# A change to a kernel

A Trainium2 kernel in Tile for eight cores. Each change is traced through the code before it is run; then its result is given, and at the end why.

## The inputs

From the reference program:

~~~python
D_MODEL = 1024
BATCH = 1
SEQ = 1024
DEPTH = 2
GRID_W = 64
CTX_LEN = 256
D_MIX = D_MODEL
HEAD_DIM = 64
ATT_W = D_MIX // 2
N_HEADS = ATT_W // HEAD_DIM
N_KV_HEADS = 2
GQA_GROUP = N_HEADS // N_KV_HEADS
KV_W = N_KV_HEADS * HEAD_DIM
CONV_W = D_MIX // 4
FOUR_W = D_MIX - ATT_W - CONV_W
FOUR_HEADS = 4
FOUR_HEAD_DIM = FOUR_W // FOUR_HEADS
CONV_K = 31
WINDOW = 128
BLOCK = 128
ROPE_BASE = 10000.0
EPS = 1e-6
NEG_INF = -1e30
SPLITS = (ATT_W, KV_W, KV_W, ATT_W, CONV_W, CONV_W, CONV_W, FOUR_W, FOUR_W)
IN_W = ATT_W + 2 * KV_W + ATT_W + 3 * CONV_W + 2 * FOUR_W
kernel_name = 'hybrid_conv_fourier_swa_diffusion_block'
_drawn_inputs = setup_float32
def setup_float32(seed: int = 0) -> dict:
    key = jax.random.key(0)
    ks = jax.random.split(key, 20)
    f32 = jnp.float32
    nrm = lambda k, shp, s: jax.random.normal(k, shp, f32) * s
    return {
        'x': nrm(ks[0], (BATCH, SEQ, D_MODEL), 1.0),
        'c': nrm(ks[1], (BATCH, D_MODEL), 1.0),
        'ctx': nrm(ks[2], (BATCH, CTX_LEN, D_MODEL), 1.0),
        'c_ctx': nrm(ks[3], (D_MODEL,), 1.0),
        'w_ada': nrm(ks[4], (DEPTH, D_MODEL, 3 * D_MODEL), 0.5 * D_MODEL ** -0.5),
        'b_ada': nrm(ks[5], (DEPTH, 3 * D_MODEL), 0.02),
        'norm_g': 1.0 + nrm(ks[6], (DEPTH, D_MODEL), 0.02),
        'w_in': nrm(ks[7], (DEPTH, D_MODEL, IN_W), D_MODEL ** -0.5),
        'attn_sink': nrm(ks[8], (DEPTH, N_HEADS), 0.5),
        'conv_w': nrm(ks[9], (DEPTH, CONV_K, CONV_W), CONV_K ** -0.5),
        'conv_b': nrm(ks[10], (DEPTH, CONV_W), 0.02),
        'conv_ln_g': 1.0 + nrm(ks[11], (DEPTH, CONV_W), 0.02),
        'conv_ln_b': nrm(ks[12], (DEPTH, CONV_W), 0.02),
        'w_four': nrm(ks[13], (DEPTH, FOUR_W, FOUR_W), FOUR_W ** -0.5),
        'b_four': nrm(ks[14], (DEPTH, FOUR_W), 0.02),
        'w_out': nrm(ks[15], (DEPTH, D_MIX, D_MODEL), D_MIX ** -0.5),
        'final_g': 1.0 + nrm(ks[16], (D_MODEL,), 0.02),
    }
def setup_float32(seed=0):
    import zlib
    import numpy as np
    out = dict(_drawn_inputs(seed))
    spreads = {}
    factors = {'ctx': 4.338,
     'b_ada': 4.798,
     'norm_g': 8.0,
     'attn_sink': 8.0,
     'conv_b': 8.0,
     'conv_ln_g': 8.0,
     'conv_ln_b': 8.0,
     'b_four': 8.0,
     'final_g': 2.86}
    for name, (base, spread) in spreads.items():
        noise = np.random.default_rng([zlib.crc32(name.encode()), seed]).standard_normal(out[name].shape)
        drawn = base * np.exp(spread * noise) if base else spread * noise
        out[name] = __import__('jax').numpy.asarray(drawn.astype(out[name].dtype))
    for name, factor in factors.items():
        out[name] = (out[name] * factor).astype(out[name].dtype)
    return out
def setup_inputs():
    return {k: jnp.asarray(v).astype(jnp.bfloat16) for k, v in setup_float32(0).items()}
~~~

## The kernel

This version passes the check below. Parts that the changes do not touch are left out, as marked.

~~~python
from types import SimpleNamespace
import numpy as np
import ml_dtypes
import concourse.bass as bass
import concourse.tile as tile
from concourse import mybir
BF = mybir.dt.bfloat16
F32 = mybir.dt.float32
HF = mybir.dt.float16
I32 = mybir.dt.int32
A = mybir.AluOpType
AF = mybir.ActivationFunctionType
AX = mybir.AxisListType
ALL = ("core_a", "core_b", "hbm")
GROUPS = [list(range(8))]
EPS = 1e-6
NEG = -1e30
SWAP = [i ^ 16 for i in range(32)]
def input_shard_spec():
    return {
        "x": (None, ALL, None),
        "ctx": (None, ALL, None),
        "w_ada": (None, None, ALL),
    }
def _bf(a):
    return np.ascontiguousarray(a).astype(ml_dtypes.bfloat16)
def _tables():
    rope = np.zeros((8, 128, 256), np.float64)
    core = np.zeros((8, 128, 642), np.float64)
    dft = np.zeros((8, 128, 1024 + 2 * 64), np.float64)
    i = np.arange(128)
    for r in range(8):
        mp = np.where(i[None, :] >= i[:, None], 0.0, NEG)
        mn = np.where(i[None, :] <= i[:, None], 0.0, NEG)
        if r == 0:
            mp = np.full((128, 128), NEG)
        if r == 7:
            mn = np.full((128, 128), NEG)
        core[r, :, 0:128] = mp
        core[r, :, 256:384] = mn
        n = 128 * r + i
        pos = np.stack([n // 64, n % 64])
        fr = 10000.0 ** (-np.arange(16) / 16.0)
        for p in range(128):
            ax = (p % 64) // 32
            hf = (p % 32) // 16
            ang = pos[ax] * fr[p % 16]
            rope[r, p, 0:128] = np.cos(ang)
            rope[r, p, 128:256] = np.sin(ang) * (-1.0 if hf == 0 else 1.0)
        core[r, :, 640] = 0.0 if r == 0 else 1.0
        core[r, :, 641] = 0.0 if r == 7 else 1.0
        nn = 128 * np.arange(4)[None, :] + i[:, None]
        for e in range(2):
            mm = 128 * r + 2 * np.arange(64) + e
            th = 2 * np.pi * ((nn[:, :, None] * mm[None, None, :]) % 1024) / 1024.0
            dft[r, :, 512 * e:512 * e + 512] = np.concatenate([np.cos(th), np.sin(th)], 2).reshape(128, 512) / 32.0
        cr = (32 * (i // 16) + 2 * (i % 16))[:, None] + np.arange(2)[None, :]
        m = 32 * r + np.arange(32)
        th = 2 * np.pi * ((cr[:, :, None] * m[None, None, :]) % 256) / 256.0
        dft[r, :, 1024:] = np.concatenate([np.cos(th), np.sin(th)], 2).reshape(128, 128) / 16.0
    const = np.zeros((128, 5 * 128 + 35), np.float64)
    const[:, 0:128] = np.eye(128)
    d = np.arange(64)
    th = 2 * np.pi * ((d[:, None] * d[None, :]) % 64) / 64.0
    for h in range(2):
        s = slice(64 * h, 64 * h + 64)
        const[s, 128 + 64 * h:192 + 64 * h] = np.cos(th) / 8.0
        const[s, 256 + 64 * h:320 + 64 * h] = -np.sin(th) / 8.0
    const[:, 384:512] = np.eye(128) - 1 / 256.0
    for g in range(4):
        const[g, 512 + 32 * g:544 + 32 * g] = 1.0
    const[i, 640 + i % 32] = 0.5
    for j, e in enumerate((EPS * 1024, EPS, EPS / 4)):
        hi = float(np.float32(ml_dtypes.bfloat16(e)))
        const[0, 672 + j] = hi
# ... lines 76 to 102 stand in the diff
    V, S, G, T = nc.vector, nc.scalar, nc.gpsimd, nc.tensor
    tcore, trope, tdft, tconst = _tables()
    D_core = nc.inline_tensor(tcore, name="tabcore")
    D_rope = nc.inline_tensor(trope, name="tabrope")
    D_dft = nc.inline_tensor(tdft, name="tabdft")
    D_const = nc.inline_tensor(tconst, name="tabconst")
    w_in, w_out, w_ada, w_four = ins["w_in"], ins["w_out"], ins["w_ada"], ins["w_four"]
    ET = mybir.EngineType
    from contextlib import ExitStack
    with ExitStack() as es:
        P = es.enter_context(tc.sbuf_pool(name="sb", bufs=1))
        PSF = es.enter_context(tc.psum_pool(name="psf", bufs=7))
        PSO = es.enter_context(tc.psum_pool(name="pso", bufs=1))
        es.enter_context(tc.manual_schedule(engines={ET.PE, ET.DVE, ET.Activation, ET.SP, ET.Pool}))
        def sb(shape, dt, name, bufs=1, tag=None):
            return P.tile(shape, dt, name=name, tag=tag or name, bufs=bufs)
        def bank(dt=F32):
            return PSF.tile([128, 512 if dt == F32 else 1024], dt, name="bk", tag="bk")
        pid_v = nc.vector.partition_id()
        prev_v = (pid_v + 7) % 8
        next_v = (pid_v + 1) % 8
        chain = []
        def after(inst, prev):
            tc.add_manual_dep(getattr(inst, "ins", inst), getattr(prev, "ins", prev).name, mybir.DependencyInfo(
                mybir.DependencyClass.Sync, mybir.DependencyReason.DATA), reason="dma window")
        def wload(dst, src, window=4):
            d = nc.sync.dma_start(dst, src)
            if len(chain) >= window:
                after(d, chain[-window])
            chain.append(d)
            return d
        cv = sb([16, 128], BF, "cv")
        nc.scalar.dma_start(cv[0:8, :], ins["c"][:, :].rearrange("o (k p) -> (o k) p", p=128))
        nc.scalar.dma_start(cv[8:16, :], ins["c_ctx"][:].rearrange("(k p) -> k p", p=128))
        const = sb([128, 675], BF, "const")
        nc.sync.dma_start(const[:, 0:128], D_const[:, 0:128])
        nc.gpsimd.dma_start(const[:, 128:675], D_const[:, 128:675])
        xr = sb([128, 1024], BF, "xr")
        nc.sync.dma_start(xr[:], ins["x"][0])
        cr = sb([32, 1024], BF, "cr")
        nc.scalar.dma_start(cr[:], ins["ctx"][0])
        wada = []
        def load_ada(l):
            t = sb([128, 8, 384], BF, f"wada{l}", tag="wada")
            for h in range(4):
                wload(t[:, 2 * h:2 * h + 2, :], w_ada[l, 256 * h:256 * h + 256, :].rearrange("(k p) c -> p k c", p=128))
            wada.append(t)
        load_ada(0)
        vecs = {}
        late = []
        VO = {}
        o = 0
        for i, names in enumerate(((("b_ada", 48), ("norm_g", 16)),
                                   (("conv_b", 4), ("conv_ln_g", 4), ("conv_ln_b", 4), ("b_four", 4), ("final_g", 8)))):
            vecs[i] = sb([sum(s for _, s in names), 128], BF, f"vec{i}")
            r = 0
            for nm, shp in names:
                def ld(nm=nm, shp=shp, r=r, i=i):
                    src = ins[nm][:] if nm == "final_g" else ins[nm][:, :].flatten()
                    nc.gpsimd.dma_start(vecs[i][r:r + shp, :], src.rearrange("(k p) -> k p", p=128))
                if i == 0:
                    ld()
                else:
                    late.append(ld)
                VO[nm] = o
                o += shp
                r += shp
        cw = sb([128, 128], BF, "cw")
        V.memset(cw[:], 0.0)
        core = sb([128, 642], BF, "core")
        rope = sb([128, 256], F32, "rope")
        dft = sb([128, 1152], HF, "dft")
        pid_s = nc.sync.partition_id()
        CH = dict(kv=(512, 768), cb=(1536, 1792), ca=(1280, 1536), fu=(2048, 2304), q=(0, 512),
                  ga=(768, 1280), gc=(1792, 2048), gf=(2304, 2560))
        W = [{}, {}]
        WO = [None, None]
        wf = [None, None]
        def load_in(l, names, upto=8):
            first = None
            rest = []
            for nm in names:
                a, b = CH[nm]
                t = sb([128, 8, b - a], BF, f"w_{nm}{l}", tag=f"w_{nm}")
# ... lines 187 to 197 left out
        def load_out(l):
            t = sb([128, 8, 1024], BF, f"wo{l}")
# ... lines 200 to 204 left out
        load_in(0, ["kv", "fu"])
# ... lines 206 to 208 left out
        cen = const[:, 384:512]
        mask32 = const[:, 640:672]
        ones = sb([128, 128], BF, "ones")
# ... lines 212 to 215 left out
        o256 = sb([128, 128], BF, "o256")
        V.memset(o256[:], 1.0 / 256)
        n256 = sb([128, 128], BF, "n256")
# ... lines 219 to 224 left out
        pt = bank(BF)
# ... lines 226 to 234 left out
        sqj = sb([128, 512], BF, "sqj", tag="sq")
        sqk = sb([128, 512], BF, "sqk", tag="eo")
# ... lines 237 to 242 left out
        def ada_part(l):
            pa = bank()
            for k in range(8):
                for j in range(3):
                    if l == 0 and k == 6 and j == 0:
                        warm_pe(2)
                    T.matmul(pa[:, 2 * j:2 * j + 2], wada[l][:, k, 128 * j:128 * j + 128], cs[:, k, :],
                             start=(k == 0 and j == 0), stop=(k == 7), skip_group_check=True)
            am = sb([128, 6], F32, f"am{l}")
            am_inst.append(V.tensor_scalar(am[:], pa[:, 0:6], 0.5, None, op0=A.mult))
            return am
        def open_cc(outs, n):
            cm = tc.collective(replica_groups=GROUPS, shared_outs=[o_[:] for o_ in outs], sems=n)
# ... lines 256 to 268 left out
        def gather(cc, i, pairs):
            inc = 0
            for dst, src, pat, kw in pairs:
                inc += cc.remote_dma_broadcast_einops(dst[:], src[:], remote_sem=cc.sems[i], repeat=pat, **kw)
            cc.wait_inc(cc.sems[i], inc, acquire=[p[0][:] for p in pairs])
        ROWS = "R p f -> S p R f"
        CROWS = ("R (p b) f -> S (R p) b f", dict(sizes=dict(b=2, p=16)))
        epr = sb([2, 3, 160], BF, "epr")
# ... lines 277 to 293 left out
        ag, evA, evB, evc, evK, evF, (cm, cc) = receive_buffers(0)
        sk1 = sb([1, 16], BF, "sk1")
        nc.gpsimd.dma_start(sk1[:], ins["attn_sink"][:, :].flatten().rearrange("(o f) -> o f", o=1))
        sk4 = sb([4, 4], BF, "sk4")
        with nc.allow_non_contiguous_dma("tiny"):
            nc.gpsimd.dma_start(sk4[:], ins["attn_sink"][:, :].rearrange("l (v g) -> g (l v)", g=4))
        for ld in late:
# ... lines 301 to 303 left out
        gather(cc, 0, [(ag, am, ROWS, {})])
# ... lines 305 to 310 left out
        gate_first = load_in(0, ["cb", "ca"])
        after(gate_first, am_inst[0])
        nc.sync.dma_start(rope[:], D_rope[bass.ds(pid_s, 1), :, :].rearrange("a p f -> p (a f)"))
# ... lines 314 to 321 left out
        for nm, rows, c, tag in (("x", 128, 0, "kr"), ("c", 32, 1, "mark")):
            d = dxc[nm] = sb([128, 2, rows], BF, f"d_{nm}", tag=tag)
# ... lines 324 to 328 left out
        for h in range(2):
            px = bank(BF)
# ... lines 331 to 349 left out
        def ada_vectors(l, ag):
            ad = sb([128, 24, 2], F32, f"ada{l}")
# ... lines 352 to 358 left out
        cwt = sb([128, 128], BF, "cwt")
# ... lines 360 to 362 left out
        def late_pe():
            lb.extend([bank(BF), bank()])
# ... lines 365 to 368 left out
        def late_dve():
# ... lines 370 to 373 left out
            g0 = VO["conv_ln_g"]
            V.tensor_scalar(lnp[:, 0:4], vt[:, g0:g0 + 4], 0.1875, None, op0=A.mult)
            V.tensor_scalar(lnp[:, 4:8], vt[:, g0 + 4:g0 + 8], 0.5, None, op0=A.mult)
        gt0 = ada_vectors(0, ag)
# ... lines 378 to 380 left out
        def taps_table(l):
            d = sb([128, 64, 32], BF, f"dg{l}", tag="dg")
# ... lines 383 to 387 left out
        n = SimpleNamespace(ag=ag, ev={0: SimpleNamespace(A=evA, B=evB, c=evc, F=evF)}, cm=cm, cc=cc, XT=XT, xm=xm, gt0=gt0, sent=None)
        pending, twins = {}, {}
        for l in range(2):
# ... lines 391 to 425 left out
            if c0:
# ... lines 427 to 446 left out
                @step("v.xmc")
                def _():
                    V.tensor_tensor(n.xm[:, :, 128:160], xnp[2][:, 0:256].rearrange("p (k n) -> p k n", k=8), bc(SC[l]), op=A.mult)
                @step("v.hxc", "gv")
                def _(E):
                    E.tensor_tensor(hx[:, :, 128:160], n.xm[:, :, 128:160], bc(SH[l]), op=A.add)
                @step("g.xmd", "gv")
                def _(E):
                    E.tensor_tensor(n.xm[:, :, 128:160], n.xm[:, :, 128:160], bc(SH[l]), op=A.add)
                @step("v.hlc", "vg")
                def _(E):
                    E.tensor_tensor(n.hl[:, :, 128:160], n.xm[:, :, 128:160], hx[:, :, 128:160], op=A.subtract)
            else:
                n.xn = sb([128, 8, 128], F32, "xn1", tag="xn")
                HS = [hx]
                for i_ in range(4):
                    @step(f"v.xn{i_}", "vg")
                    def _(E, i=i_):
                        E.tensor_tensor(n.xn[:, 2 * i:2 * i + 2, :], n.xs[:, 2 * i:2 * i + 2, :], n.R[:, 0:128].unsqueeze(1).broadcast_to([128, 2, 128]), op=A.mult)
# ... lines 466 to 472 left out
                @step("v.gt1")
                def _():
                    n.gt1()
            def vrow(k):
                T.matmul(n.pv[:, 0:128], hx[:, k, 0:128], w["kv"][:, k, 128:256], start=(k == 0), stop=(k == 7), skip_group_check=True)
            def frow(k):
                T.matmul(n.pf[:, 0:256], hx[:, k, 0:128], w["fu"][:, k, :], start=(k == 0), stop=(k == 7), skip_group_check=True)
            if c0:
                @step("p.vf")
# ... lines 482 to 491 left out
                @step("p.kl")
# ... lines 493 to 495 left out
            else:
                @step("p.fu")
# ... lines 498 to 509 left out
            def _():
                if c0:
                    S.copy(exA[:, oV:oV + 128], n.pv[:, 0:128])
                else:
                    V.scalar_tensor_tensor(exA[:, oV:oV + 128], n.pkv[:, 128:256], n.R[:, 128:129], n.bv[:], op0=A.mult, op1=A.add)
            @step("v.k")
            def _():
                ksw = sb([128, 128], F32, "ksw")
                kc = sb([128, 128], F32, "kc")
                if c0:
                    pk = n.pk
                    V.stream_shuffle(ksw[:], pk[:, 0:128], SWAP)
                    V.tensor_tensor(kc[:], pk[:, 0:128], rope[:, 0:128], op=A.mult)
                    V.tensor_tensor(ksw[:], ksw[:], rope[:, 128:256], op=A.mult)
                    V.tensor_tensor(kc[:], kc[:], ksw[:], op=A.add)
                    V.tensor_copy(exA[:, 0:128], kc[:])
                    V.tensor_tensor(exA[:, oL:oL + 128], kc[:], exA[:, 0:128], op=A.subtract)
                else:
                    kr = sb([128, 128], F32, "kr")
                    V.tensor_tensor(kr[:], n.pkv[:, 0:128], n.R[:, 0:128], op=A.mult)
                    V.stream_shuffle(ksw[:], kr[:], SWAP)
                    V.scalar_tensor_tensor(kc[:], kr[:], n.bk_[:, 0:1], rope[:, 0:128], op0=A.add, op1=A.mult)
                    V.scalar_tensor_tensor(ksw[:], ksw[:], n.bk_[:, 32:33], rope[:, 128:256], op0=A.add, op1=A.mult)
                    V.tensor_tensor(exA[:, 0:128], kc[:], ksw[:], op=A.add)
            nb = sb([128, 3, wA], HF, f"nb{l}", tag="nb")
            @step("g.A")
            def _():
                gather(n.cc, 1, [(n.ev[l].A, exA, ROWS, {})])
# ... lines 538 to 540 left out
            @step("g.own", "gvs")
            def _(E):
                copy(E, nb[:, 1, :], exA[:])
            tb = sb([128, 2, 160], F32, "tb")
            ub = sb([128, 2, 224], HF, "ub")
            @step("s.tb")
            def _():
                S.activation(tb[:, :, :nr], n.pb[:, 0:2 * nr].rearrange("p (t n) -> p t n", t=2), AF.Tanh, scale=0.5)
            @step("p.ca")
            def _():
                n.pa = bank()
                for t in range(2):
                    for k in range(8):
                        mm(n.pa[:, nr * t:nr * t + nr], w["ca"][:, k, 128 * t:128 * t + 128], hx, k, nr, start=(k == 0 and t == 0), stop=(k == 7))
            @step("v.ub")
            def _():
                pav = n.pa[:, 0:2 * nr].rearrange("p (t n) -> p t n", t=2)
                n.glu = V.scalar_tensor_tensor(ub[:, :, 16:144], tb[:, :, 0:128], 1.0, pav[:, :, 0:128], op0=A.add, op1=A.mult)
                if c0:
                    V.scalar_tensor_tensor(ub[:, :, 176:208], tb[:, :, 128:160], 1.0, pav[:, :, 128:160], op0=A.add, op1=A.mult)
            @step("v.hal", "vgs")
            def _(E):
                hal = exB[:, 0:64 * nx].rearrange("p (e x t n) -> p e t x n", e=2, x=nx, t=2)
                for e, (s0, s1) in enumerate(((16, 176), (128, 192))):
                    for x in range(nx):
                        copy(E, hal[:, e, :, x, :], ub[:, :, (s0, s1)[x]:(s0, s1)[x] + 16])
            @step("s.fu", "sv")
            def _(E):
                copy(E, exF[:], n.pf[:, 0:256])
            if c0:
                cT = sb([128, 96], HF, "cT")
                @step("p.cT")
                def _():
                    n.pvc = bank()
                    for c, wt in enumerate((w["kv"][:, :, 128:256], w["fu"][:, :, 0:128], w["fu"][:, :, 128:256])):
                        for k in range(8):
                            T.matmul(n.pvc[:, 32 * c:32 * c + 32], wt[:, k, :], hx[:, k, 128:160], start=(c == 0 and k == 0), stop=(k == 7), skip_group_check=True)
                @step("s.cT", "sv")
                def _(E):
                    copy(E, cT[:], n.pvc[:, 0:96])
                @step("p.cX")
                def _():
                    n.pcx = bank(HF)
                    for c in range(3):
                        T.transpose(n.pcx[0:32, 128 * c:128 * c + 128], cT[:, 32 * c:32 * c + 32], id16[:])
                @step("v.kc")
# ... lines 587 to 590 left out
                @step("s.vc", "sv")
                def _(E):
                    copy(E, exc[:], n.pcx[0:32, 0:384])
            @step("g.B")
            def _():
                gather(n.cc, 2, [(n.ev[l].B, exB, ROWS, {})] + ([(n.ev[l].c, exc, *CROWS)] if c0 else []))
                mark = sb([1, 1], F32, f"mark{l}" if l else "mark")
                n.sent = G.memset(mark[:], 0.0)
            @step("g.F")
            def _():
                gather(n.cc, 3 + l, [(n.ev[l].F, exF, ROWS, {})])
# ... lines 602 to 604 left out
            @step("g.dg")
            def _():
                n.dg = taps_table(l)
            if c0:
                @step("d.0")
                def _():
                    for i, ld in enumerate(ga_rest):
# ... lines 612 to 615 left out
                def _():
                    first = wload(core[:], D_core[bass.ds(pid_s, 1), :, :].rearrange("a p f -> p (a f)"))
                    after(first, n.sent_a)
                @step("d.wf")
                def _():
                    for i in range(2):
                        wf[i] = sb([128, 2, 256], BF, f"wf{i}")
                        ld = wload(wf[i][:], w_four[i].rearrange("(t p) c -> p t c", p=128))
# ... lines 624 to 626 left out
                def _():
                    ld = load_in(0, ["gc", "gf"])
                    after(ld, n.sent)
                    wload(dft[:], D_dft[bass.ds(pid_s, 1), :, :].rearrange("a p f -> p (a f)"))
# ... lines 631 to 633 left out
                @step("p.late")
                def _():
                    late_pe()
                @step("v.late")
# ... lines 638 to 643 left out
            @step("v.nb", "vgs")
            def _(E):
                copy(E, nb[:, 0, :], n.ev[l].A[:, bass.ds(prev_v, 1), :].rearrange("p a n -> p (a n)"))
                copy(E, nb[:, 2, :], n.ev[l].A[:, bass.ds(next_v, 1), :].rearrange("p a n -> p (a n)"))
# ... lines 648 to 653 left out
            q1, q2 = q12[:, 0:4, :], q12[:, 4:8, :]
            n.pq = {}
            for gp_ in range(2):
                gs_ = slice(2 * gp_, 2 * gp_ + 2)
                @step(f"p.q{gp_}")
                def _(gp=gp_):
                    pq = bank()
                    for gi in range(2):
                        g = 2 * gp + gi
                        for i, h_ in enumerate(HS[:1]):
# ... lines 664 to 669 left out
                def _(gp=gp_, gs=gs_):
                    for gi in range(2):
                        V.stream_shuffle(q2[:, 2 * gp + gi, :], n.pq[gp][:, gi, 0:128], SWAP)
                    V.tensor_tensor(q1[:, gs, :], n.pq[gp][:, :, 0:128], rope[:, 0:128].unsqueeze(1).broadcast_to([128, 2, 128]), op=A.mult)
                @step(f"v.qb{gp_}", "vg")
                def _(E, gs=gs_):
                    E.tensor_tensor(q2[:, gs, :], q2[:, gs, :], rope[:, 128:256].unsqueeze(1).broadcast_to([128, 2, 128]), op=A.mult)
                    if c0:
                        E.tensor_tensor(q1[:, gs, :], q1[:, gs, :], q2[:, gs, :], op=A.add)
                    else:
                        E.tensor_tensor(qT[:, gs, :], q1[:, gs, :], q2[:, gs, :], op=A.add)
                if c0:
# ... lines 682 to 685 left out
                    def _(E, gs=gs_):
                        copy(E, qT[:, gs, :], q1[:, gs, :])
                    @step(f"v.ql{gp_}")
                    def _(gp=gp_, gs=gs_):
                        V.tensor_tensor(qcl[:, gs, :], n.pq[gp][:, :, 128:160], qc[:, gs, :], op=A.subtract)
                        V.tensor_tensor(qTl[:, gs, :], q1[:, gs, :], qT[:, gs, :], op=A.subtract)
# ... lines 692 to 720 left out
            def kctx(o=None):
                if not c0:
                    return n.ev[l].K[:]
                return n.ev[l].B[:, :, oKC:oKC + 32] if o is None else n.ev[l].B[:, :, oLC:oLC + 32]
            for g_ in range(4):
                @step(f"p.loc{g_}")
                def _(g=g_):
                    n.pl[g, 0] = pl = [bank(), bank()]
                    ps_ = [(qT, 0)] + ([(qTl, 0), (qT, oL)] if c0 else [])
                    for i, (qq, o_) in enumerate(ps_):
                        for kv in range(2):
                            T.matmul(pl[kv][:, 0:384].rearrange("p (b n) -> p b n", b=3), qq[HSL[kv], g, :], nb[HSL[kv], :, o_:o_ + 128],
# ... lines 733 to 740 left out
                def _(g=g_):
                    n.pl[g, 1] = pl = [bank(), bank()]
                    ps_ = [(qT, None)] + ([(qTl, None), (qT, 1)] if c0 else [])
                    for i, (qq, o_) in enumerate(ps_):
# ... lines 745 to 752 left out
                for kv_ in range(2):
# ... lines 754 to 769 left out
                    def _(g=g_, kv=kv_):
                        if g == 0 and kv == 0:
                            n.po = PSO.tile([128, 512], F32, name="po", tag="po")[:].rearrange("p (v g d) -> p v g d", v=2, g=4)
                        for j in range(5):
                            vv = nb[:, j, oV:oV + 128] if j < 3 else n.ev[l].c[:, j - 3, 0:128]
# ... lines 775 to 800 left out
            @step("v.halo", "vg")
            def _(E):
                evh = n.ev[l].B[:, :, 0:64 * nx].rearrange("p r (e x t n) -> p r e t x n", e=2, x=nx, t=2)
                for x in range(nx):
                    b0_ = 160 * x
                    b1_ = (144, 208)[x]
                    E.tensor_scalar(ub[:, :, b0_:b0_ + 16], evh[:, bass.ds(prev_v, 1), 1, :, x, :].rearrange("p r t n -> p (r t) n"), core[:, 640:641], None, op0=A.mult)
                    E.tensor_scalar(ub[:, :, b1_:b1_ + 16], evh[:, bass.ds(next_v, 1), 0, :, x, :].rearrange("p r t n -> p (r t) n"), core[:, 641:642], None, op0=A.mult)
            for e_ in range(2):
                @step(f"g.eo{e_}", "gv")
                def _(E, e=e_):
                    E.tensor_tensor(eo[:, e], n.ev[l].F[:, 0:4, :], n.ev[l].F[:, 4:8, :], op=(A.add, A.subtract)[e])
# ... lines 813 to 817 left out
            for i_, b0_ in enumerate(ush):
                nb_ = min(pb_, 8 - b0_)
                @step(f"p.sh{i_}")
                def _(b0=b0_, m_=nb_):
                    n.pu[b0] = pu = bank()
                    for bi in range(m_):
                        t, bb = (b0 + bi) // 4, (b0 + bi) % 4
                        for s in range(4):
                            T.matmul(pu[32 * s:32 * s + 32, nu * bi:nu * bi + nu], ident[:, 32 * bb:32 * bb + 32], ub[:, t, s + 1:s + 1 + nu],
# ... lines 827 to 832 left out
            for t_ in range(2):
                @step(f"p.conv{t_}")
                def _(t=t_):
                    n.pc[t] = pc = bank()
                    for j in range(8):
                        for bb in range(4):
                            T.matmul(pc[32 * bb:32 * bb + 32, 0:ny], n.dg[:, 8 * j + 4 * t + bb, :], us[:, 4 * t + bb, 4 * j:4 * j + ny],
# ... lines 840 to 845 left out
            ysq = sb([128, 2, 160], BF, "ysq")
            yc = sb([128, 2, 160], HF, "yc")
            z0 = sb([128, 2, 160], HF, "z0")
            tz = sb([128, 2, 160], HF, "tz")
            z1 = sb([128, 2, 160], HF, "z1")
            z2 = sb([128, 2, 160], HF, "z2")
            @step("p.cen")
            def _():
                n.pcen = bank()
                for t in range(2):
                    for s in range(2):
                        T.matmul(n.pcen[:, 256 * t:256 * t + nr], cen if s == t else n256[:], ysb[:, s, :nr], start=(s == 0 and t == 0), stop=(s == 1), skip_group_check=True)
            @step("s.ysq")
            def _():
                S.activation(ysq[:, :, :nr], n.pcen[:].rearrange("p (t n) -> p t n", t=2)[:, :, :nr], AF.Square)
            @step("s.ycc", "sv")
            def _(E):
                copy(E, yc[:, :, :nr], n.pcen[:].rearrange("p (t n) -> p t n", t=2)[:, :, :nr])
            @step("p.var")
            def _():
                n.pvr = bank()
                for t in range(2):
                    T.matmul(n.pvr[:, :nr], o256[:], ysq[:, t, :nr], start=(t == 0), stop=(t == 1))
                add_eps(n.pvr[:, :nr], 1, nr)
            @step("v.lnr")
            def _():
                n.Rc = rsqrt(n.pvr[:, :nr], nr)
            @step("v.z0", "vg")
            def _(E):
                E.tensor_tensor(z0[:, :, :nr], yc[:, :, :nr], n.Rc[:, :nr].unsqueeze(1).broadcast_to([128, 2, nr]), op=A.mult)
            def hgb(t):
                return lnp[:, 2 * l + t:2 * l + t + 1], lnp[:, 4 + 2 * l + t:4 + 2 * l + t + 1]
            @step("s.tz")
            def _():
                for t in range(2):
                    S.activation(tz[:, t, :nr], z0[:, t, :nr], AF.Tanh, scale=hgb(t)[0], bias=hgb(t)[1])
            @step("v.z1", "vg")
            def _(E):
                for t in range(2):
                    E.tensor_scalar(z1[:, t, :nr], z0[:, t, :nr], *hgb(t), op0=A.mult, op1=A.add)
            @step("v.z2")
            def _():
                V.scalar_tensor_tensor(z2[:, :, :nr], tz[:, :, :nr], 1.0, z1[:, :, :nr], op0=A.add, op1=A.mult)
            @step("v.yc", "vg")
            def _(E):
                E.tensor_tensor(yT[:, 4:6, :nr], z2[:, :, :nr], G2[:, 4:6, :nr], op=A.mult)
# ... lines 892 to 894 left out
            for t_ in range(2):
                @step(f"p.fold{t_}")
                def _(t=t_):
                    n.pm[t] = pm = bank()
                    T.matmul(pm[:, 0:256], bdc, wf[l][:, t, :], start=True, stop=True)
                    T.matmul(pm[:, 256:512], bds, wf[l][:, t, :], start=True, stop=True)
# ... lines 901 to 943 left out
            if c0:
# ... lines 945 to 951 left out
                @step("p.ca0")
                def _():
                    n.bk = [bank(), bank()]
                    for i, (qq, o_) in enumerate(((qc, None), (qcl, None), (qc, 1))):
                        for kv in range(2):
                            T.matmul(n.bk[kv][:, 0:256].rearrange("p (r n) -> p r n", r=8), qq[HSL[kv]], kctx(o_)[HSL[kv]], start=(i == 0), stop=(i == 2), skip_group_check=True)
                @step("v.ca0")
                def _():
                    n.msc = sb([128, 2, 256], F32, "msc", tag="xm")
                    for kv in range(2):
                        V.tensor_tensor_reduce(n.msc[:, kv, :], n.bk[kv][:, 0:256], core[:, 384:640], 1.0, snc()[:, kv:kv + 1], A.add, A.max, accum_out=mc[:, kv:kv + 1])
                    V.tensor_scalar(nbc[:], mc[:], -0.125, None, op0=A.mult)
                    V.scalar_tensor_tensor(esc[:], snc(), 0.125, nbc[:], op0=A.mult, op1=A.add)
                @step("s.ca0")
# ... lines 966 to 970 left out
                @step("v.ca1")
# ... lines 972 to 974 left out
                @step("p.ca2")
# ... lines 976 to 980 left out
                @step("v.ca2", "vs")
# ... lines 982 to 984 left out
                @step("p.ca3")
# ... lines 986 to 990 left out
                @step("v.ca3")
                def _():
                    V.tensor_tensor(atc[:], n.pcc[:, 0:128].rearrange("p (v d) -> p v d", v=2), dnc[:].unsqueeze(2).broadcast_to([128, 2, 64]), op=A.mult)
                @step("p.ca4")
# ... lines 995 to 1001 left out
                @step("v.ca4")
                def _():
                    V.tensor_tensor(yT[:, 0:4, 128:160], n.pct[:, 0:128].rearrange("p (g n) -> p g n", g=4), G2[:, 0:4, 128:160], op=A.mult)
                @step("x.ada")
                def _():
                    n.am1 = ada_part(1)
                @step("v.gt0")
                def _():
                    n.gt0()
                @step("g.cc")
                def _():
                    n.ag, evA, evB, evc, evK, evF, (n.cm, n.cc) = receive_buffers(1)
                    n.ev[1] = SimpleNamespace(A=evA, B=evB, c=evc, K=evK, F=evF)
                    gather(n.cc, 0, [(n.ag, n.am1, ROWS, {})])
                @step("v.ada")
                def _():
                    n.gt1 = ada_vectors(1, n.ag)
# ... lines 1019 to 1021 left out
                @step("p.bk")
# ... lines 1023 to 1028 left out
                @step("s.bk")
# ... lines 1030 to 1034 left out
                @step("v.bk")
# ... lines 1036 to 1038 left out
                for i_ in range(4):
# ... lines 1040 to 1045 left out
                    def _(i=i_):
                        if i == 0:
                            n.sq1 = sb([128, 8, 160], BF, "sq1", tag="sq")
# ... lines 1049 to 1051 left out
                        if i == 0:
                            n.pkv = bank()
                        for f in (2 * i, 2 * i + 1):
                            T.matmul(n.pkv[:, 0:128], kv1(f, 0), n.xs[:, f, :], start=(f == 0), stop=(f == 7), skip_group_check=True)
                            T.matmul(n.pkv[:, 128:256], n.xs[:, f, :], kv1(f, 1), start=False, stop=(f == 7), skip_group_check=True)
                    @step(f"p.st{i_}")
                    def _(i=i_):
                        if i == 0:
                            n.psq = bank()
                        for f in (2 * i, 2 * i + 1):
                            T.matmul(n.psq[:, 0:128], ones[:], n.sq1[:, f, 0:128], start=(f == 0), stop=(f == 7), skip_group_check=True)
                            T.matmul(n.psq[:, 128:129], n.sq1[:, f, 0:128], ones[:, 0:1], start=False, stop=(f == 7), skip_group_check=True)
                        if i == 3:
                            add_eps(n.psq[:, 0:129], 2, 129)
                n.xs = None
                def xs_tile():
                    n.xs = n.xs or sb([128, 8, 128], HF, "xs", tag="xr")
                for f_ in range(8):
                    @step(f"s.xs{f_}", "sgv")
                    def _(E, f=f_):
                        xs_tile()
                        if E is S:
                            S.activation(n.xs[:, f, :], n.XN[:, f, 0:128], AF.Copy, scale=SC[1][:, f, 0:1])
                        else:
                            E.tensor_scalar(n.xs[:, f, :], n.XN[:, f, 0:128], SC[1][:, f, 0:1], None, op0=A.mult)
                for i_ in range(2):
                    @step(f"p.wc{i_}")
                    def _(i=i_):
                        if i == 0:
                            n.pwc = bank()
                        for f in range(4 * i, 4 * i + 4):
                            for k in range(8):
                                T.matmul(n.pwc[:, 32 * f:32 * f + 32], WO[l][:, k, 128 * f:128 * f + 128], yT[:, k, 128:160],
                                         start=(f == 0 and k == 0), stop=(k == 7), skip_group_check=True)
                @step("v.R")
                def _():
                    n.R = rsqrt(n.psq[:, 0:129], 129)
                    n.XT = n.XN
                XO = n.XT
                xnc = sb([128, 8, 32], F32, "xnc")
                hxc = sb([128, 8, 32], HF, "hxc")
                exK = sb([128, 32], HF, "exK")
                excc = sb([32, 128], HF, "exc1")
                @step("v.cres")
                def _():
                    V.tensor_tensor(xnc[:], n.pwc[:, 0:256].rearrange("p (f n) -> p f n", f=8), bc(GT[0]), op=A.mult)
                    V.tensor_tensor(n.XN[:, :, 128:160], xnc[:], XO[:, :, 128:160], op=A.add)
                @step("s.csq")
                def _():
                    S.activation(n.sq1[:, :, 128:160], n.XN[:, :, 128:160], AF.Square, scale=1 / 64)
                @step("p.cst")
                def _():
                    n.pqc = bank()
                    for f in range(8):
                        T.matmul(n.pqc[:, 0:32], ones[:], n.sq1[:, f, 128:160], start=(f == 0), stop=(f == 7))
                    add_eps(n.pqc[:, 0:32], 2, 32)
                @step("g.cx", "gv")
                def _(E):
                    E.tensor_tensor(xnc[:], n.XN[:, :, 128:160], bc(SC[1]), op=A.mult)
                @step("v.crs")
                def _():
                    n.Rc_ = rsqrt(n.pqc[:, 0:32], 32)
                @step("v.chx", "vg")
                def _(E):
                    E.tensor_tensor(xnc[:], xnc[:], n.Rc_[:, 0:32].unsqueeze(1).broadcast_to([128, 8, 32]), op=A.mult)
                    E.tensor_tensor(hxc[:], xnc[:], bc(SH[1]), op=A.add)
                @step("p.ckv1")
                def _():
                    n.pck = bank()
                    for k in range(8):
                        T.matmul(n.pck[:, 128:160], kv1(k, 0), hxc[:, k, :], start=(k == 0), stop=(k == 7), skip_group_check=True)
                    for k in range(8):
                        T.matmul(n.pck[0:32, 0:128], hxc[:, k, :], kv1(k, 1), start=False, stop=(k == 7), skip_group_check=True)
                @step("s.ck", "sv")
                def _(E):
                    copy(E, exK[:], n.pck[:, 128:160])
                    copy(E, excc[:], n.pck[0:32, 0:128])
                @step("g.C")
                def _():
                    gather(n.cc, 3, [(n.ev[1].K, exK, ROWS, {}), (n.ev[1].c, excc, *CROWS)])
# ... lines 1132 to 1139 stand in the diff
                dgf = sb([128, 8, 128], HF, "dgf", tag="xn")
                @step("g.dgf", "gv")
                def _(E):
                    E.tensor_tensor(dgf[:], ident.unsqueeze(1).broadcast_to([128, 8, 128]), vt[:, 80:88].unsqueeze(2).broadcast_to([128, 8, 128]), op=A.mult)
                for i_ in range(4):
                    @step(f"v.r{i_}")
                    def _(i=i_):
                        for f in (2 * i, 2 * i + 1):
                            V.scalar_tensor_tensor(xe[:, f, :], n.pw[i][:, 128 * (f % 2):128 * (f % 2) + 128], GT[1][:, f, 0:1], n.XT[:, f, 0:128], op0=A.mult, op1=A.add)
                    @step(f"s.r{i_}")
                    def _(i=i_):
                        S.activation(sqf[:, 2 * i:2 * i + 2, :], xe[:, 2 * i:2 * i + 2, :], AF.Square)
                    @step(f"p.ss{i_}")
                    def _(i=i_):
                        if i == 0:
                            n.pss = bank()
                        for f in (2 * i, 2 * i + 1):
                            T.matmul(n.pss[:, 0:1], sqf[:, f, :], ones[:, 0:1], start=(f == 0), stop=(f == 7))
                        if i == 3:
                            T.matmul(n.pss[:, 0:1], ones[0:2, :], epr[:, 0, 0:1], start=False, stop=True, skip_group_check=True)
                    @step(f"p.z{i_}")
                    def _(i=i_):
                        if i % 2 == 0:
                            n.pz[i // 2] = bank()
                        for f in (2 * i, 2 * i + 1):
                            T.matmul(n.pz[i // 2][:, 128 * (f % 4):128 * (f % 4) + 128], xe[:, f, :], dgf[:, f, :], start=(f % 4 == 0), stop=True, skip_group_check=True)
                n.pz = {}
            for name in ORDER[l].split():
                if name == "w":
                    warm_pe(1)
                else:
                    run = steps.pop(name)
                    for other in twins.pop(name, ()):
                        steps.pop(other)
                        twins.pop(other)
                    run()
# ... lines 1176 to 1202 stand in the diff
~~~

## The check

Each version is built for the chip and then run in the instruction-level simulator with its race detector on. The run must end, and the outputs must be finite and agree with the reference within bounds. A version can fail by a data race, a semaphore race, a deadlock, NaN or inf, wrong values, a read of memory that it has not written, or a refusal by the build. The simulator fills memory that was never written with NaN and refuses most reads of bytes that still belong to an earlier tile. Tile gives a tile its slot at its first write; tiles of one tag take their slots in the order in which the code first writes them, while other ready work may be reordered; a deadlock over slots is found when the kernel is built.

## Change 1, to the kernel above

~~~diff
--- before.py
+++ after.py
@@ -76,27 +76,28 @@
         const[1, 672 + j] = e - hi
     return _bf(core), np.ascontiguousarray(rope).astype(np.float32), dft.astype(np.float16), _bf(const)
 from concourse.libnrt import TRN2_NUM_CORES_PER_NODE, PhysicalAddress, get_dma_mask_from_physical, logical_to_physical_core_id
+PIECES = [(0, 128), (128, 384), (384, 704), (704, 1024)]
 ORDER = [
-    """s.hh4 v.hh0 v.hh1 s.hh5 v.hh2 v.hh3 s.hh7 s.hh6 v.xmc v.hxc p.vf g.xmd g.hlc v.hm0 v.hl0 s.hm1 s.hm4 v.hl1 s.hm5 v.hl5 v.hl4 s.hm2
-v.hl2 s.hm6 v.hl6 s.hm3 v.hl3 s.v s.hm7 v.hl7 p.k p.cb0 p.kl p.cb1 s.tb v.k g.A d.1 d.0 s.fu s.own d.wf p.cT p.ca s.cT p.cX p.late
-v.ub s.hal v.kc v.late s.vc g.B g.F d.2 g.x g.dg v.nb p.q0 v.qa0 s.qc0 v.qb0 s.qT0 v.ql0 p.q1 v.qa1 v.qc1 g.qb1 s.qT1 p.loc1 v.loc1
-v.halo g.eo0 p.loc0 v.ql1 v.loc0 p.fold0 p.fold1 s.fold0 s.fold1 p.g0 s.g0 g.eo1 p.ctx0 v.g0 v.ctx0 p.sh0 s.ex00 s.ex01 p.sh1 v.us1
-p.g1 s.g1 p.loc2 v.us0 p.ctx1 v.loc2 v.g1 v.ctx1 s.ex11 s.ex10 p.sh2 p.sh3 v.us3 s.us2 p.loc3 p.g2 v.loc3 p.tp00 p.tp01 v.tp00
-s.tp01 p.ctx2 v.ctx2 s.ex21 p.conv0 s.g2 s.ex20 p.tp10 s.tp10 p.tp11 p.ctx3 v.ctx3 v.tp11 p.g3 s.g3 s.y0 v.g2 p.conv1 s.y1 s.ex30
-p.ca0 p.pv00 p.pv01 p.cen s.ysq s.ycc v.ca0 p.tp21 s.ca0 p.pv10 p.var s.tp21 s.ex31 v.lnr v.g3 p.tp20 p.dft0 s.dft0 s.tp20 v.z0
-p.pv11 p.ca2 x.ada g.cc p.tp30 v.z1 p.tp31 v.tp31 v.ca1 s.tz p.dft1 v.dft1 s.tp30 v.z2 v.es1 g.yc v.es0 s.es0 s.es1 p.fo0 p.fo1
-p.pv30 p.pv20 p.pv31 v.fo0 s.ca2 v.fo1 p.pv21 v.rd0 v.rd1 p.ca3 v.at0 v.at1 v.ca3 p.oa1 p.oa0 p.at0 v.ada p.at1 v.y1 v.y0 v.gt0
-p.oa2 p.ca4 p.ob0 p.oa3 p.ob2 v.r0 s.r0 s.xs0 g.xs1 p.ob1 v.r1 s.r1 s.xs2 s.xs3 p.st0 v.r2 s.r2 p.xk0 p.ob3 p.st1 v.r3 s.r3 g.xs5
-v.xs6 v.ca4 s.xs7 s.xs4 p.st2 p.xk1 p.st3 p.xk2 p.xk3 p.bk s.bk v.R v.bk p.wc0 p.wc1""",
-    """g.dg v.k v.v g.xn0 g.A g.own s.hx0 v.hx1 v.xn1 s.hx3 s.hx2 v.xn2 g.hx4 s.hx5 v.xn3 v.hx6 s.hx7 v.cres s.csq v.cx p.q0 p.cst p.q1
-v.qa0 g.qb0 v.nb v.crs v.chx p.cb0 p.loc0 p.ckv1 s.ck g.C v.qa1 v.qb1 v.loc0 p.loc1 p.cb1 s.tb v.gt1 v.loc1 p.ca v.ub p.fu v.hal
-s.fu g.F g.B g.x g.fin g.eo0 d.3 p.ctx0 v.ctx0 s.ex00 s.ex01 p.fold1 p.fold0 p.loc2 s.fold0 s.fold1 v.loc2 p.loc3 p.ctx1 v.ctx1
-v.loc3 s.ex11 s.ex10 p.tp00 p.g0 s.g0 p.ctx2 v.ctx2 v.tp00 p.tp01 v.halo p.sh1 p.sh0 s.us0 s.ex21 v.eo1 p.sh2 v.us1 v.us2 p.tp11
-v.tp11 p.ctx3 p.tp10 v.ctx3 p.g1 s.ex30 s.g1 v.tp01 v.g1 p.conv0 s.y0 p.conv1 s.y1 s.ex20 p.g2 p.pv00 v.tp10 v.es0 v.es1 v.g0 s.g2
-p.cen s.ysq s.es0 s.es1 s.ex31 v.rd0 s.ycc p.dft1 p.var p.tp20 p.tp21 p.pv01 s.tp20 v.lnr s.tp21 v.z0 s.tz g.dgf g.z1 p.dft0 p.g3 w
-s.g3 s.dft0 v.rd1 v.g2 s.dft1 v.z2 v.g3 g.yc p.pv10 p.pv11 p.tp31 p.tp30 v.tp31 s.tp30 p.fo0 p.fo1 p.pv20 p.pv21 p.pv31 p.pv30
-v.fo0 v.fo1 v.at1 v.at0 p.oa0 p.oa1 p.at0 p.at1 p.oa2 v.y0 v.y1 p.ob0 v.r0 p.oa3 p.ob1 v.r1 s.r1 s.r0 p.ob2 v.r2 s.r2 p.ob3 v.r3
-p.z0 p.ss0 s.r3 p.z1 p.ss2 p.z2 p.ss1 p.z3 p.ss3""",
+    """s.hh5 s.hh4 v.hh2 v.hh0 v.hh1 v.hh3 s.hh7 s.hh6 v.xmc v.hxc p.vf g.xmd g.hlc v.hm0 v.hl0 s.hm4 s.hm1 v.hl1 s.hm2 s.hm5 v.hl4 v.hl2
+s.hm6 v.hl6 v.hl5 s.hm3 v.hl3 s.v s.hm7 v.hl7 p.cb0 p.k p.kl p.cb1 s.tb s.fu v.k g.A d.1 d.0 g.own d.wf p.cT p.ca s.cT p.cX p.late
+v.ub v.kc v.late s.vc g.dg g.x v.hal g.B g.F v.nb p.q0 v.qa0 d.2 s.qc0 v.qb0 s.qT0 v.ql0 p.q1 v.qa1 g.qb1 s.qT1 p.loc1 v.loc1 v.qc1
+v.halo g.eo0 p.loc0 v.ql1 v.loc0 p.fold0 p.fold1 s.fold0 s.fold1 p.g0 s.g0 g.eo1 p.ctx0 v.g0 v.ctx0 p.sh0 s.ex00 p.sh1 v.us1 p.g1
+s.g1 s.ex01 p.loc2 v.us0 p.ctx1 v.loc2 v.g1 v.ctx1 s.ex10 s.ex11 p.g2 p.sh2 p.sh3 v.us3 s.us2 p.loc3 v.loc3 p.tp01 p.tp00 s.tp01
+p.ctx2 v.ctx2 s.g2 s.tp00 p.conv0 s.ex20 s.ex21 p.tp10 v.tp10 p.tp11 v.tp11 p.ctx3 v.ctx3 p.g3 s.g3 s.y0 v.g2 p.conv1 s.y1 s.ex30
+p.ca0 p.pv00 p.cen p.pv01 s.ysq v.g3 v.ca0 p.tp21 s.ca0 p.pv10 p.var s.ex31 s.ycc v.tp21 v.lnr p.pv11 p.dft0 p.tp20 s.tp20 s.dft0
+x.ada v.z0 g.cc p.tp30 g.z1 p.tp31 v.tp31 v.ca1 p.dft1 p.ca2 v.dft1 s.tz s.tp30 v.z2 v.es1 g.yc v.es0 s.es0 s.es1 p.pv20 p.fo0
+p.fo1 p.pv30 p.pv31 v.fo0 s.ca2 v.fo1 p.pv21 v.rd0 v.rd1 v.at0 p.oa1 p.ca3 v.at1 v.ca3 p.oa0 p.at0 v.ada p.at1 v.y0 v.y1 v.gt0
+p.oa2 p.ca4 p.ob0 p.oa3 p.ob1 p.ob2 v.r0 s.r0 s.xs0 g.xs1 v.r1 v.xs3 s.r1 p.st0 v.r2 s.r2 s.xs2 p.xk0 p.ob3 p.st1 v.r3 s.r3 g.xs5
+v.xs6 v.ca4 s.xs7 v.xs4 p.st2 p.xk1 p.st3 p.xk3 p.xk2 p.bk s.bk v.R v.bk p.wc0 p.wc1""",
+    """g.dg v.k v.v g.xn0 g.A g.own s.hx0 g.hx1 v.xn1 s.hx3 s.hx2 v.xn2 g.hx4 v.xn3 v.hx6 s.hx7 s.hx5 v.cres s.csq v.cx p.q0 p.cst p.q1
+v.nb v.qa0 g.qb0 v.crs v.chx p.loc1 p.loc0 p.cb0 p.ckv1 s.ck g.C v.qa1 v.qb1 v.loc0 p.cb1 s.tb v.gt1 v.loc1 p.ca v.ub p.fu g.hal
+s.fu g.B g.F g.x g.fin p.ctx0 g.eo1 d.3 g.eo0 v.ctx0 p.loc2 s.ex00 s.ex01 p.fold1 p.loc3 p.ctx1 p.fold0 s.fold0 v.loc2 v.ctx1
+v.loc3 p.tp00 p.g0 p.ctx2 v.ctx2 s.tp00 s.g0 s.ex11 s.fold1 s.ex10 p.tp01 v.halo p.sh1 p.sh2 p.sh0 s.us0 s.ex21 v.us1 v.us2 p.tp11
+v.tp11 p.tp10 p.ctx3 v.ctx3 p.g1 s.g1 s.ex30 v.tp01 v.es1 v.g1 p.conv1 p.conv0 s.y1 s.y0 s.ex20 p.g2 v.tp10 v.es0 v.g0 s.g2 p.cen
+s.ysq s.es0 s.es1 s.ex31 v.rd0 s.ycc p.dft1 p.pv00 p.var p.pv01 p.tp20 p.dft0 p.tp21 s.tp20 v.lnr s.tp21 v.z0 s.tz g.dgf g.z1 p.g3
+s.g3 s.dft0 v.g2 v.rd1 v.dft1 v.z2 v.g3 p.tp30 p.tp31 v.tp31 g.yc p.pv20 p.pv11 s.tp30 p.pv21 p.fo0 p.fo1 p.pv10 p.pv31 p.pv30
+v.fo0 v.fo1 v.at1 v.at0 p.oa0 p.oa1 p.at0 p.at1 p.oa2 v.y0 v.y1 p.oa3 p.ob0 v.r0 p.ob1 v.r1 s.r0 s.r1 p.ob2 v.r2 s.r2 p.ob3 v.r3
+p.z0 p.ss0 s.r3 p.z1 p.z2 p.ss1 p.ss2 p.ss3 p.z3""",
 ]
 def kernel(tc, ins, outs):
     nc = tc.nc
@@ -1132,8 +1133,9 @@
             else:
                 @step("g.fin")
                 def _():
-                    n.fin = sb([128, 2, 8, 512], BF, "fin", tag="wo0")
-                    n.cfm = tc.collective(replica_groups=GROUPS, shared_outs=[n.fin[:, 0], n.fin[:, 1]], sems=2)
+                    fin = sb([128, 8192], BF, "fin", tag="wo0")
+                    n.fin = [fin[:, 8 * a:8 * b].rearrange("p (r f) -> p r f", r=8) for a, b in PIECES]
+                    n.cfm = tc.collective(replica_groups=GROUPS, shared_outs=n.fin, sems=len(PIECES))
                     n.cf = n.cfm.__enter__()
                 xe = sb([128, 8, 128], HF, "xe")
                 sqf = sb([128, 8, 128], BF, "sqf", tag="sq")
@@ -1176,27 +1178,28 @@
         assert not pending, sorted(pending)
         R = rsqrt(n.pss[:, 0:1], 1, 2)[:, 0:1]
         mine = sb([128, 1024], BF, "mine")
-        V.tensor_scalar(mine[:, 0:512], n.pz[0][:, 0:512], R[:], None, op0=A.mult)
+        for a, b in ((0, 128), (128, 512)):
+            V.tensor_scalar(mine[:, a:b], n.pz[0][:, a:b], R[:], None, op0=A.mult)
         S.activation(mine[:, 512:1024], n.pz[1][:, 0:512], AF.Identity, scale=R[:])
         out = outs[0][0].rearrange("(r p) f -> p r f", r=8)
-        n.cf.wait_entry_barrier(synchronizes=[n.fin[:, 0], n.fin[:, 1]])
+        n.cf.wait_entry_barrier(synchronizes=n.fin)
         node = TRN2_NUM_CORES_PER_NODE
         for arm in tc.SwitchCoreId([ET.Pool], n=2 * node):
             rank, parity = arm.logical % 8, arm.node_id_4 & 1
             phys = [logical_to_physical_core_id(arm.logical - rank + r, parity) for r in range(8)]
             pa = PhysicalAddress.from_phys(phys[0])
             if rank:
-                for hf in range(2):
+                for hf, (a, b) in enumerate(PIECES):
                     n.cf.remote_dma_fused([bass.RemoteDMATransfer(
                         dma_engine_mask=get_dma_mask_from_physical(phys[rank], phys[0]),
-                        srcs=[mine[:, 512 * hf:512 * hf + 512]],
-                        dsts=[bass.Dst(n.fin[:, hf, rank, :], rid=pa.rid, pnc=pa.pnc, write_sem=n.cf.sems[hf].sem)], alu_op=bass.HOSTGEN_ALU_COPY)])
+                        srcs=[mine[:, a:b]],
+                        dsts=[bass.Dst(n.fin[hf][:, rank, :], rid=pa.rid, pnc=pa.pnc, write_sem=n.cf.sems[hf].sem)], alu_op=bass.HOSTGEN_ALU_COPY)])
             else:
-                for hf in range(2):
+                for hf in range(len(PIECES)):
                     inc = sum(bin(get_dma_mask_from_physical(phys[r], phys[0])).count("1") for r in range(1, 8))
-                    n.cf.wait_inc(n.cf.sems[hf], inc, acquire=[n.fin[:, hf]])
+                    n.cf.wait_inc(n.cf.sems[hf], inc, acquire=[n.fin[hf]])
         n.cfm.__exit__(None, None, None)
         with tc.If(pid_s == 0):
             nc.sync.dma_start(out[:, 0, :], mine[:])
-            for hf in range(2):
-                nc.sync.dma_start(out[:, 1:8, 512 * hf:512 * hf + 512], n.fin[:, hf, 1:8, :])
+            for hf, (a, b) in enumerate(PIECES):
+                nc.sync.dma_start(out[:, 1:8, a:b], n.fin[hf][:, 1:8, :])
~~~

### Trace

1. The hunks, in order.
 - A new constant `PIECES` holds four column ranges.
 - Both strings of `ORDER` are rewritten. Queue positions and a few engines change, and this touches the seven "bk" PSUM slots and every buffer between steps.
 - `g.fin` makes one [128, 8192] BF tile under tag "wo0", four views of it, and four semaphores.
 - The tail splits the DVE write of `mine` in two, and loops the remote sends, waits and output DMAs over four pieces.

2. Are the pieces a partition? The widths are 128, 256, 320 and 320, which sum to 1024. The view offsets `8 * a` to `8 * b` are 0-1024, 1024-3072, 3072-5632 and 5632-8192. Each reshapes to [8, b-a], so nothing overlaps or is left out. The tile is 8192 x 2 = 16384 bytes, and the old 2 x 8 x 512 x 2 is the same, so the slot "wo0" does not grow.

3. Is `mine` complete before each send? DVE writes 0:128 and 128:512, and ACT writes 512:1024. Piece 2, columns 384:704, needs both engines. The source `mine[:, a:b]` is an ordinary tracked read of the tile, so Pool depends on both writers. The two DVE writes read `pz[0]` and ACT reads `pz[1]`. These are separate tiles, hence separate banks, so the two engines do not meet in one bank.

4. Do the semaphores match? Rank 3 sends piece 2 to `n.fin[2][:, 3, :]` with `sems[2]`. Rank 0 waits per piece for the sum of mask bits over r = 1..7, which is the same sum that seven senders contribute to that piece's own semaphore. No two pieces share one. The `acquire` names the same view that SP then reads as `[:, 1:8, :]`. Rank 0's own row comes from `mine`. The last piece writes columns 704:1024 of the output, so every column is covered.

5. Does any reader in layer 0 now come before its writer?
 - `s.hm2 s.hm5 v.hl4 v.hl2 s.hm6 v.hl6 v.hl5` keeps each hl after its hm.
 - `s.fu` still follows `p.vf`. `v.hal` follows `v.ub` and comes before `g.B`.
 - `d.2` follows `g.B`, so `n.sent` exists.
 - `v.qc1` now comes after `v.loc1` but before `v.ql1`, its reader.
 - `v.xs3` follows `v.r1`, which writes chunks 2 and 3. `v.xs4` follows `v.r2`.
 All of these close.

6. `p.xk3` now runs before `p.xk2`. Does the stop flag at f = 7 spoil the later sum at f = 4, 5? Start is true only at f = 0, in `p.xk0`, which is still first. The Trainium skill's PSUM page states that `last_mm` acts as 0x0, so the later matmuls still add. The order of the terms changes only the rounding.

7. Are the engine changes legal? `g.own`, `g.hx1`, `g.hal`, `g.z1` and `g.eo1` go to Pool. The printed `g.own`, `g.hal`, `g.z1` and `g.eo` bodies read `exA`, `ub`, `z0`, `lnp` and received SBUF buffers, none of them PSUM. Pool already runs the sibling `g.hx4`; the body of hx1 is left out. `v.dft1` in layer 1 has its form in layer 0.

8. Does layer 1 keep its order? `g.hx1` follows `g.xn0`, and `s.hx5` follows `v.xn2`. All hx steps come before `p.q0`. `p.loc1` and `p.loc0` need the first q pair, made by `g.qb0`, and `g.own` and `v.nb`. `v.halo` comes before all three sh steps, and the us steps before both convs. `p.pv00` is still the first pv step in both layers, so `po` is created before use. The dropped `w` only removes a warm-up call.

9. Can the seven banks lock? At `p.loc1 p.loc0 p.cb0 p.ckv1` in layer 1, pq1 holds 1, the two loc pairs 4, pb 1 and pck 1, which is seven. `s.ck` then frees one and `v.qa1` another. It fits.

10. The tighter place is `p.loc2 ... p.fold1 p.loc3 p.ctx1 p.fold0`: 2 + 1 + 2 + 2 = 7, and `fold0` is the eighth. Which step frees a bank? `v.loc2` does, if it is the last reader of its pair. The old order supports that: loc1, loc2, loc3 and ctx1 would need eight if banks lived until the ex steps, yet `v.ctx1` came before `s.ex11`. `v.loc2` sits on DVE, needs only `p.loc2` and earlier work, and does not wait for `fold0`. PE waits for it and goes on. There is no cycle.

11. After that, tp00, g0 and ctx2 meet fold1 and possibly loc3: 1 + 1 + 2 + 1 + 2 = 7. `s.tp00` and `s.fold1` are not behind a later PE step. The conv and dft stretch peaks at about six: g2, dft1, var, tp20, dft0 and tp21. It closes.

12. In layer 0, the output part has pw0, pw1, pw2, pct and pw3, five banks, before `v.r0`. `p.st0` comes after `v.r0` and `v.r1`, so psq and pkv fit. `p.tp01 p.tp00 s.tp01 p.ctx2` holds g2, tp00 and ctx2, four banks, plus nothing from loc after its DVE step.

13. `g.x` moves in front of `g.B` and `g.F` in layer 0; formerly it followed them. Does it end the collective that the two gathers still use? Its body is among the left-out lines. The gathers' printed code uses `n.cc` and its own semaphores 2 and 3, and each gather carries its own wait. The deciding lines are not printed, so this remains an open risk and not a finding.

14. Weighing: no printed line breaks a dependency, a bank count or a semaphore count. The riskiest new access that can be read is piece 2 of `mine`, which spans a DVE and an ACT write. It is closed by the tracked read `srcs=[mine[:, a:b]]`. The position of `g.x` keeps some doubt. The forecast is that the version passes.

Verdict before the run: it passes the check (chance of passing: 70 in 100).

### Result

The version passed the check.

## Why change 1 passed

A near version failed with a data race:

~~~text
concourse.bass_interp.WorkerRaceCondition: Worker process crashed during simulation: 1 (exit code 1)
Worker 1 raised bass_rust.RaceCondition: Multi-core race on fin_1759: prior op issued by core 7, current op issued by core 0 (detected on core 0)
READ(fin_1759) without proper synchronization with prior op WRITE(fin_1759) that updates collective_3_88 to 24, but this READ only waited on collective_3_88 >= 16. The current op is SDMA packets on HWDGE queue of SP (qSPDynamicHW) engines 0,1,2,3,4,5,6,7,8,9,10,11,12,13,14,15 (#74 on engine 0).
[cut]
~~~

From that version to this one (the hunks that bear on the fault; 2 others are left out):

~~~diff
--- before.py
+++ after.py
@@ -1196,5 +1196,5 @@
                         dsts=[bass.Dst(n.fin[hf][:, rank, :], rid=pa.rid, pnc=pa.pnc, write_sem=n.cf.sems[hf].sem)], alu_op=bass.HOSTGEN_ALU_COPY)])
             else:
-                for hf in range(2):
+                for hf in range(len(PIECES)):
                     inc = sum(bin(get_dma_mask_from_physical(phys[r], phys[0])).count("1") for r in range(1, 8))
                     n.cf.wait_inc(n.cf.sems[hf], inc, acquire=[n.fin[hf]])
~~~

Raising the number of output pieces from two to four could most easily have broken the link between the remote writes and core 0's final reads. Each piece has its own view and semaphore: `shared_outs=n.fin, sems=len(PIECES)`. By the settled tool rule, `wait_inc` executes nothing here. It declares a count, and later accesses to the buffers in `acquire=` wait for it, after the join for the largest count over the arms. Every piece therefore needs its own declaration.

`for hf in range(len(PIECES)):` supplies four, each with `acquire=[n.fin[hf]]`, so each `nc.sync.dma_start(out[:, 1:8, a:b], n.fin[hf][:, 1:8, :])` waits for all seven senders.

The near version also sent and read four pieces but declared them under `for hf in range(2):`, leaving pieces 2 and 3 uncovered. Its message fits: a READ of `fin_1759` on the SP queue on core 0 waited for `collective_3_88 >= 16`, while core 7's WRITE raises it to 24. The message does not name the piece; 2 or 3 is likely. Where the 16 comes from is not printed.

`ORDER` and the split of `mine` declare no counts, and `PIECES` sets the column ranges and how many pieces have to be covered. The kernel before the change had two halves, so `range(2)` covered them all.

On a chip. No chip run of this version is shown, and a pass in the simulator leaves that open.

The trace in hindsight. The forecast was right. Step 4 decided it: one count per piece, on its own semaphore, with `acquire` naming the view that SP later reads.

Step 4 is false in "Rank 0 waits per piece": the call only declares the count, and the later output reads wait. Step 13 is false in the same way, "each gather carries its own wait": the wait falls on later accesses to the acquired buffers.

The other numbers recount correctly: 16384 bytes, widths summing to 1024, and bank sums of 7, 7 and 7 in steps 9 to 11.

Step 13's doubt about `g.x` rested on left-out lines, and the pass settles it for the simulator. Steps 5, 7, 9, 10, 11 and 12 also relied partly on left-out bodies.

To carry over. When a remote transfer is split into more pieces, each with its own semaphore, check that the loop of `wait_inc` declarations covers as many pieces as the send and read loops, and that each `acquire` names the view that is later read.
